# A change to a kernel

A Trainium2 kernel in raw Bass. Each change is traced through the code before it is run; then its result is given, and at the end why.

## The inputs

From the reference program:

~~~python
D_MODEL = 1024
BATCH = 1
SEQ = 256
DEPTH = 2
A_HEADS = 4
A_KEY_DIM = 128
A_VAL_DIM = 128
A_KEY_WIDTH = A_HEADS * A_KEY_DIM
A_WIDTH = A_HEADS * A_VAL_DIM
HGRN_CHUNK = 64
B_WIDTH = D_MODEL - A_WIDTH
B_BLOCKS = 8
B_BLOCK_DIM = B_WIDTH // B_BLOCKS
B_CONV = 4
RG_C = 8.0
C_HEADS = 16
C_HEAD_DIM = D_MODEL // C_HEADS
Q_BLOCK = 128
D_FF = 2816
FFN_CONV = 3
EPS = 1e-6
N_EVEN = (DEPTH + 1) // 2
N_ODD = DEPTH // 2
EVEN_SIZES = (A_KEY_WIDTH, A_KEY_WIDTH, A_WIDTH, A_WIDTH, B_WIDTH, B_WIDTH)
EVEN_IN = sum(EVEN_SIZES)
ODD_SIZES = (D_MODEL, D_MODEL, D_MODEL, C_HEADS)
ODD_IN = sum(ODD_SIZES)
N_MIXERS = 2
N_EVEN_2 = (DEPTH + 1) // 2
N_ODD_2 = DEPTH // 2
MLA_HEADS = 16
QK_NOPE = 64
QK_ROPE = 32
V_DIM = 64
Q_LORA = 384
KV_LORA = 256
MLA_IN = Q_LORA + KV_LORA + QK_ROPE
ROPE_THETA = 10000.0
NEG_INF = -1e30
S5_GROUP = 16
S5_GROUPS = D_MODEL // S5_GROUP
S5_STATE = 64
DT_MIN = 0.001
DT_MAX = 0.1
N_EXPERTS = 8
TOP_K = 2
D_FF_EXPERT = 3584
def setup_inputs(seed=0):
    out = dict(first_inputs(seed))
    for name, value in second_inputs(seed + 1).items():
        if name != "x":
            out[name + "_2"] = value
    return out
def setup_inputs(seed=0):
    import zlib
    import numpy as np
    out = dict(_drawn_inputs(seed))
    spreads = {}
    factors = {'hgrn_lb_logits': 4.924,
     'rg_ba': 8.0,
     'rg_bx': 8.0,
     'ffn_conv_b': 3.364,
     'mix_norm_2': 2.893,
     'mla_q_norm_2': 8.0,
     'mla_kv_norm_2': 5.224,
     's5_lambda_re_2': 64.0,
     's5_lambda_im_2': 26.824,
     's5_log_dt_2': 39.2,
     's5_b_re_2': 59.384,
     's5_b_im_2': 50.248,
     's5_c_re_2': 29.936,
     's5_c_im_2': 51.24,
     'ffn_norm_2': 3.825}
    for name, (base, spread) in spreads.items():
        noise = np.random.default_rng([zlib.crc32(name.encode()), seed]).standard_normal(out[name].shape)
        drawn = base * np.exp(spread * noise) if base else spread * noise
        out[name] = __import__('jax').numpy.asarray(drawn.astype(out[name].dtype))
    for name, factor in factors.items():
        out[name] = (out[name] * factor).astype(out[name].dtype)
    return out
~~~

## The kernel

This version passes the check below. Parts that the changes do not touch are left out, as marked.

~~~python
from contextlib import ExitStack
import numpy as np
import concourse.bass as bass
from concourse import mybir
P = 128
T = 256
D = 1024
KD = D // P
HEADS = 16
HD = D // HEADS
ROPE = 32
EPS = 1e-6
NEG = -1e30
A_HEADS = 4
CHUNK = 64
NCHUNK = T // CHUNK
RG_C = 8.0
RG_TILES = 4
FF = 2816
FF_TILES = FF // P
# ... lines 21 to 27 left out
UNIT_TILES = 6
WORK = 4
# ... lines 30 to 46 left out
LINEAR = {
# ... lines 48 to 52 left out
def phase_units(name):
    if name in LINEAR:
        tiles, k = LINEAR[name]
        per = UNIT_TILES if k == KD else tiles
        return [min(per, tiles - t) * k * P for t in range(0, tiles, per)]
    if name == "odd_v":
        return [KD * 512] * 2
    if name == "mla_uv":
        return [2 * D]
    return [SLOT] * (FF_TILES // FT_UNIT)
# ... lines 63 to 71 left out
TILE0, _t = {}, 0
for _name in LINEAR_ORDER:
    TILE0[_name] = _t
# ... lines 75 to 80 left out
NORMS = [("n0", 8), ("n1", 8), ("n2", 8), ("n3", 8), ("n4", 8), ("n5", 8), ("n6", 8), ("n7", 8),
# ... lines 82 to 88 left out
H0, Y0, _h, _t = {}, {}, 0, 0
for _name, _c in NORMS:
    if _name in PRE:
        H0[_name] = _h
# ... lines 93 to 98 left out
VEC = {}
# ... lines 100 to 109 left out
CST = {}
# ... lines 111 to 115 left out
class Order:
    def __init__(self, eng, sem):
        self.eng, self.sem, self.n = eng, sem, 0
    def mark(self, instruction):
        instruction.then_inc(self.sem, 1)
        self.n += 1
        return self.n
    def wait(self, n=None):
        self.eng.wait_ge(self.sem, self.n if n is None else n)
def build_program(nc, a):
    ctx = ExitStack()
    with ctx:
# ... lines 128 to 133 left out
        hT = sb("hT", [P, KD, T])
        sq = sb("sq", [P, KD, T])
        yT = sb("yT", [P, KD, T])
        mixT = sb("mixT", [P, KD, T])
        proj = sb("proj", [P, 20, T])
        vtok = sb("vtok", [P, 2, D])
        scr = sb("scr", [P, 38 * T])
        xbp = sb("xbp", [P, RG_TILES, T + 3])
        rgw = sb("rgw", [P, 2, RG_TILES, P])
# ... lines 143 to 146 left out
        ones = sb("ones", [P, P])
# ... lines 148 to 154 left out
        ident = cst[:, CST["ident"]:CST["ident"] + P]
# ... lines 156 to 159 left out
        before = cst[:, CST["before"]:CST["before"] + P]
        iota8 = cst[:, CST["iota8"]:CST["iota8"] + 8]
        def v(name, i, n=1):
            return vec[:, VEC[name] + i:VEC[name] + i + n]
        def part(start, tiles=1):
            return scr[:, start * T:(start + tiles) * T]
        ps = ctx.enter_context(nc.psum_tensor("ps", [P, 8, 512], F32))
        def acc(i):
# ... lines 168 to 173 stand in the diff
            return ps[:, 4 + f % 2 * 2 + k, 0:T]
        small_loaded = sem("small_loaded")
        x_loaded = sem("x_loaded")
        s5_loaded = sem("s5_loaded")
        slot_loaded = [sem(f"slot_loaded{i}") for i in range(SLOTS)]
        slot_free = sem("slot_free")
# ... lines 180 to 182 left out
        h_ready = sem("h_ready")
# ... lines 184 to 189 left out
        tile_ready = sem("tile_ready")
        tile_taken = sem("tile_taken")
# ... lines 192 to 199 left out
        mix_ready = sem("mix_ready")
        act_own, dve_own = sem("act_own"), sem("dve_own")
        hg = {n: sem("hg_" + n) for n in (
            "forget", "logf", "bcum", "decay", "exps", "gated", "vturned", "vtaken", "scores",
            "scopied", "masked", "kturned", "ktaken", "upd", "state", "out", "outtaken", "total",
            "root", "lbdiff", "lbexp")}
        rg = {n: sem("rg_" + n) for n in (
# ... lines 207 to 210 left out
        s5 = {n: sem("s5_" + n) for n in (
            "dt", "angle", "mag", "trig", "bbar", "bturned", "btaken", "steps", "turns", "phase", "sincos",
            "bu", "rotated", "turned", "sums", "state", "y", "ysum", "z")}
# ... lines 214 to 220 left out
        out_turned, out_taken, out_stored = sem("out_turned"), sem("out_taken"), sem("out_stored")
        kh, lf, bc, eb, en, ed = (part(4 * i, 4) for i in range(6))
        qd, kd, ku, oo, rr = lf, en, ed, kh, bc
# ... lines 224 to 233 stand in the diff
        negc = scr[0:HEADS, 4 * T:4 * T + 3 * P]
        mraw = part(0, 6).rearrange("p (a n) -> p a n", a=6)
        mnorm = part(6, 5).rearrange("p (a n) -> p a n", a=5)
# ... lines 237 to 245 left out
        ss, scs, sA, sB, sC, sD = zip(fours[1:7], (
            fours[7], proj[:, 16:20], mixT[:, 0:4], mixT[:, 4:8], proj[:, 8:12], proj[:, 12:16]))
# ... lines 248 to 269 left out
        def _(sp):
            sp.dma_start(proj[:, 0:8].rearrange("p a n -> p (a n)").rearrange(
                "p (g d) -> p g d", g=2), a["x"].rearrange("g p d -> p g d")).then_inc(x_loaded, 16)
            for dst, name in ((cst[:, :], "cst"), (vec[:, :], "vec"), (wf[:, :, :], "wf"),
                              (wr[:, :, :], "wr"), (rgw[:, :, :, :], "rgw"),
                              (pos_i[:, :], "positions")):
                sp.dma_start(dst, a[name]).then_inc(small_loaded, 16)
            for name in STREAM:
                sizes, u0, w = phase_units(name), UNIT0[name], a["w_" + name]
                def load(u, unit, name=name, sizes=sizes, w=w, u0=u0):
                    sp.wait_ge(slot_free, unit + u0 + 1)
# ... lines 281 to 298 left out
            for h in range(HALVES):
                sp.wait_ge(slot_free, SLOTS + max(n for n in range(len(LOADED))
# ... lines 301 to 312 left out
        def _(pool):
            pool.memset(ones[:, :], 1.0).then_inc(cleared, 1)
            pool.memset(xbp[:, :, 0:3], 0.0).then_inc(cleared, 1)
            pool.wait_ge(hg["scopied"], 2)
            pool.affine_select(out=sc, in_=sc, pattern=[[0, 16], [1, CHUNK]], base=0,
                               channel_multiplier=-1, compare_op=ALU.is_ge, fill=0.0
                               ).then_inc(hg["masked"], 1)
            def phase(q):
                if q >= 2:
                    pool.wait_ge(s5["state"], q - 1)
# ... lines 323 to 326 left out
                pool.tensor_tensor(sv, sv, ss[q % 2], ALU.subtract).then_inc(s5["phase"], 1)
# ... lines 328 to 337 left out
        def _(act):
            own = Order(act, act_own)
            def squares(name, src, ready, first, at_=0):
                for c in range(dict(NORMS)[name]):
                    act.wait_ge(ready, first + c + 1)
                    act.activation(sq[:, at_ + c], src[:, c], ACT.Square).then_inc(sq_ready, 1)
            def root(name):
# ... lines 345 to 348 left out
                act.activation(rms[:, :], sum_of(name), ACT.Sqrt, bias=EPS,
                               scale=1.0 / (P * dict(NORMS)[name])).then_inc(rms_ready, 1)
            def pre_norm(name):
                squares(name, xT, x_ready, (X_VERSION[name] - 1) * KD)
                root(name)
# ... lines 354 to 360 stand in the diff
                    if i < KD:
                        take(phase, i, yT[:, i])
                    if i:
                        act.wait_ge(tile_taken, TILE0[phase] + i)
                        act.activation(sq[:, i - 1], yT[:, i - 1], ACT.Square).then_inc(sq_ready, 1)
                root(name)
            def post_ffn_norm(no, name):
                for i in range(KD):
                    act.wait_ge(acc_ready, no * KD + i // 2 * 2 + 2)
# ... lines 370 to 423 stand in the diff
                def exponents(h):
                    act.wait_ge(at["max"], n0 + h + 1)
                    if h >= 4:
                        act.wait_ge(at["pturned"], n0 + h - 3)
                    act.activation(pbuf[h % 4][:, 0:P], ps[:, 4 + h % 4, 0:P], ACT.Exp,
                                   bias=stat[:, h, 3:4], scale=scale_of[kind],
                                   accum_out=stat[:, h, 5:6])
                    act.activation(pbuf[h % 4][:, P:3 * P], ps[:, 4 + h % 4, P:3 * P], ACT.Exp,
                                   bias=stat[:, h, 4:5], scale=scale_of[kind],
                                   accum_out=stat[:, h, 6:7]).then_inc(at["exp"], 1)
                def turned(p):
                    act.wait_ge(at["pturned"], n0 + 2 * p + 1)
# ... lines 436 to 439 left out
                def mixed(p):
                    act.wait_ge(at["out"], p0 + p + 1)
                    act.activation(mixT[:, p], ps[:, p % 2, 0:T], ACT.Copy).then_inc(mix_ready, 1)
# ... lines 443 to 452 left out
            def take_values(n0):
                for i in range(4):
                    act.wait_ge(at["vtile"], n0 + i + 1)
                    half, g = divmod(i, 2)
                    act.activation(vtok[:, g, half * 512:half * 512 + 512], ps[:, 2 * g + half, :],
                                   ACT.Copy).then_inc(at["vtaken"], 1)
            def fox():
                act.wait_ge(at["flog"], 1)
                act.activation(fz, acc(2)[0:HEADS], ACT.Identity,
                               bias=vec[0:HEADS, VEC["fox_bias"]:VEC["fox_bias"] + 1]
# ... lines 463 to 465 left out
                own.wait()
                own.mark(act.activation(fa, fa, ACT.Exp, scale=-1.0))
                own.wait()
                act.activation(fa, fa, ACT.Ln, bias=1.0).then_inc(at["logsig"], 1)
# ... lines 470 to 473 left out
            def feed_forward(phase, conv):
                layer = {"ffn0": 0, "ffn1": 1}.get(phase, 0)
                def hidden(j, f, i):
# ... lines 477 to 485 left out
                    bias = vec[:, bass.ds(VEC["ffn_conv_b"] + layer * 2 * FF_TILES + f, 1)]
# ... lines 487 to 506 left out
            def s5_parameters(k):
# ... lines 508 to 515 left out
                act.activation(s5p[:, COS], s5p[:, ABS], ACT.Sin, scale=-1.0,
                               bias=float(np.pi / 2)).then_inc(s5["trig"], 1)
# ... lines 518 to 541 left out
            def s5_mixer():
# ... lines 543 to 550 left out
                def sincos(q):
# ... lines 552 to 556 left out
                    act.activation(scs[q % 2], scs[q % 2], ACT.Sin, scale=-TWO_PI_SAFE,
                                   bias=float(np.pi / 2)).then_inc(s5["sincos"], 1)
# ... lines 559 to 655 left out
        def _(pe):
            def need(phase, u):
                n = UNIT0[phase] + u
                pe.wait_ge(slot_loaded[n % SLOTS], LOADED[n])
                return slots[n % SLOTS]
            def total(name, at_=0):
                tiles = dict(NORMS)[name]
# ... lines 663 to 669 left out
            def linear(phase, src, ready, first, some=None, ring=WORK, bank0=4):
                tiles, k = LINEAR[phase]
                per = UNIT_TILES if k == KD else tiles
                for i in some or range(tiles):
                    n = TILE0[phase] + i
                    if i % per == 0 or some:
                        w = need(phase, i // per)
                    if n >= ring:
                        pe.wait_ge(tile_taken, n - ring + 1)
                    for c in range(k):
                        if i == 0:
                            pe.wait_ge(ready, first + c + 1)
                        o = ((i % per) * k + c) * P
                        m = pe.matmul(ps[:, bank0 + n % ring, 0:T], w[:, o:o + P], src[:, c],
                                      start=c == 0, stop=c == k - 1, skip_group_check=True)
                    m.then_inc(tile_ready, 1)
                    if i % per == per - 1 or i == tiles - 1:
                        pe.wait_ge(tile_ready, n + 1)
                        pe.sem_inc(slot_free, 1)
            def feed_forward(phase):
# ... lines 690 to 702 left out
                def down(f, i, first=False, last=False):
# ... lines 704 to 712 left out
                    if half == FT_UNIT - 1 and not last:
                        m.then_inc(slot_free, 1)
                w = need(phase, 0)
                if phase == "ffn2":
                    pe.wait_ge(tile_taken, TILE0["mla_o"] + KD)
                for c in range(KD):
                    pe.wait_ge(h_ready, H0[LATE[phase]] + c + 1)
# ... lines 720 to 725 left out
                total(LATE[phase])
# ... lines 727 to 733 left out
                for f in range(8 * loops + 1, n_ft):
                    if f + 1 < n_ft:
                        up(f + 1, 0)
                    down(f, 0, last=f == n_ft - 1)
# ... lines 738 to 804 stand in the diff
                def scores(p):
                    if p >= 2:
                        pe.wait_ge(at["exp"], n0 + 2 * p - 2)
                    heads = (2 * p, 2 * p + 1)
                    products(heads)
                    for h in heads:
                        for c in (0, 2 * P):
                            m = pe.matmul(ps[:, 4 + h % 4, c:c + P], ident, mask, start=False,
                                          stop=True, skip_group_check=True)
                        m.then_inc(at["scores"], 1)
                def turn(h):
                    pe.wait_ge(at["prob"], n0 + h + 1)
# ... lines 817 to 822 left out
                def output(p):
                    pe.wait_ge(at["eventaken"], p0 + p + 1)
                    pe.wait_ge(at["oddtaken"], p0 + p + 1)
                    if p >= 2:
                        pe.wait_ge(mix_ready, mix_at[kind] + p - 1)
# ... lines 828 to 834 left out
                pe.wait_ge(at["vtaken"], 4 if kind == "fox" else 8)
# ... lines 836 to 852 left out
            def values(phase, src, k, n0):
                units = len(phase_units(phase))
                for half in range(2):
                    if half < units:
                        w = need(phase, half)
                    for g in range(2):
                        for c in range(k):
                            o = c * 512 if units == 2 else c * D + half * 512
                            m = pe.matmul(ps[:, 2 * g + half, :], src[:, c, g * P:(g + 1) * P],
                                          w[:, o:o + 512], start=c == 0, stop=c == k - 1,
                                          skip_group_check=True)
# ... lines 864 to 885 left out
            def mla():
# ... lines 887 to 903 left out
                def products(heads):
                    head_products(heads)
                    for qb in range(2):
                        for h in heads:
                            r = ROPE * (h % 4)
                            pe.matmul(ps[:, 4 + h % 4, qb * P:(2 * qb + 1) * P],
                                      proj[r:r + ROPE, 16 + h // 4, qb * P:(qb + 1) * P],
                                      kpe[r:r + ROPE, 0:(qb + 1) * P], start=False, stop=False,
                                      skip_group_check=True)
                attention("mla", products)
                linear("mla_o", mixT, mix_ready, mix0["mla_o"])
            def s5_mixer():
# ... lines 916 to 919 left out
                    pe.wait_ge(tile_taken, TILE0["s5_in"] + q + 1)
# ... lines 921 to 929 left out
                def outputs(q):
                    pe.wait_ge(s5["state"], q + 1)
                    if q >= 2:
                        pe.wait_ge(s5["ysum"], q - 1)
                    for j in range(4):
                        k = 32 * j
                        terms = [(r, x[q % 2]) for r, x in ((0, sA), (0, sC), (1, sB), (1, sD))]
                        for i, (r, x) in enumerate(terms):
                            m = pe.matmul(ps[k:k + 32, q % 2, 0:T], cT[:, r, q, k:k + 32],
                                          x[:, j], start=i == 0, stop=i == 3,
                                          skip_group_check=True)
                    m.then_inc(s5["y"], 1)
# ... lines 942 to 959 left out
            def router():
# ... lines 961 to 975 left out
                for g in range(2):
                    o = ps[:, 3, g * 8:g * 8 + 8]
                    pe.matmul(o, before, sel[:, g], start=True, stop=g == 0, skip_group_check=True)
                    if g:
                        pe.matmul(o, ones[:, :], sel[:, 0], start=False, stop=True,
                                  skip_group_check=True)
                for g in range(2):
                    m = pe.matmul(ps[:, 3, 16:24], ones[:, :], sel[:, g], start=g == 0, stop=g == 1,
                                  skip_group_check=True)
# ... lines 985 to 989 left out
            def experts_dense():
# ... lines 991 to 998 left out
                for b in range(4):
                    pe.matmul(ps[:, b, 0:1], ident, mask[:, 0:1], start=True, stop=False,
                              skip_group_check=True)
# ... lines 1002 to 1091 left out
            def experts():
                pe.sem_inc(moe_free, HALVES)
# ... lines 1094 to 1101 left out
            pe.sem_inc(slot_free, SLOTS)
# ... lines 1103 to 1105 left out
            xin = proj[:, 0:8].rearrange("p a n -> p (a n)")
            for c in range(KD):
                for g in range(2):
                    m = pe.transpose(acc(c)[:, g * P:(g + 1) * P],
                                     xin[:, g * D + c * P:g * D + (c + 1) * P], ident)
# ... lines 1111 to 1117 stand in the diff
            feed_forward("ffn0")
            total("n3")
            total("n4")
            fox()
            linear("odd_out", mixT, mix_ready, mix0["odd_out"])
            total("n5")
            feed_forward("ffn1")
            total("n7")
# ... lines 1126 to 1131 left out
            pe.wait_ge(h_ready, H0["mf"] + KD)
# ... lines 1133 to 1139 left out
        def _(dve):
            own = Order(dve, dve_own)
            def step(instruction):
                own.mark(instruction)
                own.wait()
            def scale_tile(name, c, src, dst, gain):
                dve.scalar_tensor_tensor(out=dst, in0=src, scalar=gain, in1=rstd[:, :],
                                         op0=ALU.mult, op1=ALU.mult
                                         ).then_inc(h_ready if name in H0 else y_scaled, 1)
            def gain_tile(name, c, gain, i0):
                dve.wait_ge(x_ready, (X_VERSION[name] - 1) * KD + c + 1)
                dve.tensor_scalar(hT[:, c], xT[:, c], v(gain, i0 + c), None, ALU.mult
                                  ).then_inc(h_ready, 1)
# ... lines 1153 to 1157 left out
            def pre_norm(name, src, dst, gain, i0):
                reciprocal(name)
                for c in range(dict(NORMS)[name]):
                    scale_tile(name, c, src[:, c], dst[:, c], v(gain, i0 + c))
            def post_norm(name, i0, src=None, late=None):
                reciprocal(name)
                for c in range(KD + 2 if late else KD + 1):
# ... lines 1165 to 1168 left out
                    if c < KD:
                        scale_tile(name, c, yT[:, c] if src is None else src(c), yT[:, c],
                                   v("norm_gains", i0 + c))
                    if c:
                        dve.wait_ge(y_scaled, Y0[name] + c)
# ... lines 1174 to 1182 stand in the diff
                dve.wait_ge(hg["forget"], 4)
                own.mark(dve.tensor_scalar(kh, proj[:, 4:8].rearrange("p a n -> p (a n)"), -1.0, 1.0,
                                           ALU.mult, ALU.add))
                dve.wait_ge(hg["logf"], 1)
                for h in range(A_HEADS):
                    dve.tensor_tensor_scan(bc[:, h * T:(h + 1) * T], chunk_mask,
                                           lf[:, h * T:(h + 1) * T], 0.0, ALU.mult, ALU.add
                                           ).then_inc(hg["bcum"], 1)
                dve.wait_ge(hg["bcum"], 4)
                b3 = bc.rearrange("p (n c) -> p n c", c=CHUNK)
# ... lines 1193 to 1232 stand in the diff
                    for h in range(A_HEADS):
# ... lines 1234 to 1241 stand in the diff
                step(dve.tensor_tensor_scan(gi_.rearrange("p a n -> p (a n)"),
# ... lines 1243 to 1249 stand in the diff
                    step(dve.reciprocal(rr[:, t], rr[:, t]))
# ... lines 1251 to 1257 stand in the diff
                def maximum(h):
                    dve.wait_ge(at["scores"], n0 + h + 1)
                    step(dve.tensor_reduce(stat[:, h, 0:3], ps[:, 4 + h % 4, 0:3 * P].rearrange(
# ... lines 1261 to 1265 left out
                def normalize(h):
                    dve.wait_ge(at["exp"], n0 + h + 1)
# ... lines 1268 to 1272 left out
                def turned(p):
                    dve.wait_ge(at["pturned"], n0 + 2 * p + 2)
# ... lines 1275 to 1298 left out
            def feed_forward(phase, conv):
# ... lines 1300 to 1305 left out
                def convolve(j, f, half, buf, done, count):
                    p = (gnorm, vnorm)[half][j % 2]
                    dve.scalar_tensor_tensor(out=buf[:, 1:T], in0=p[:, 0:T - 1],
                                             scalar=taps(1, f, half), in1=buf[:, 1:T],
                                             op0=ALU.mult, op1=ALU.add).then_inc(conv_step, 1)
                    dve.wait_ge(conv_step, count)
                    dve.scalar_tensor_tensor(out=buf[:, 2:T], in0=p[:, 0:T - 2],
                                             scalar=taps(0, f, half), in1=buf[:, 2:T],
                                             op0=ALU.mult, op1=ALU.add).then_inc(done, 1)
# ... lines 1315 to 1596 left out
            dve.wait_ge(rg["softplus"], 1)
            step(dve.tensor_tensor(tiny[:, SPM, 0:4], tiny[:, SPM, 0:4], tiny[:, SPL, 0:4], ALU.add))
            dve.tensor_scalar(tiny[:, SP4, 0:4], tiny[:, SPM, 0:4], RG_C / 2, None, ALU.mult
                              ).then_inc(rg["rate"], 1)
            dve.tensor_scalar(tiny[:, SP8, 0:4], tiny[:, SPM, 0:4], -RG_C, None, ALU.mult
                              ).then_inc(rg["rate"], 1)
# ... lines 1603 to 1627 left out
def linear_units(w, sizes):
    flat = weight_tiles(w).reshape(P, -1)
    out, at = np.zeros((len(sizes), P, max(sizes)), w.dtype), 0
    for i, n in enumerate(sizes):
        out[i, :, :n] = flat[:, at:at + n]
        at += n
    return out
def ffn_units(gate, up, down):
    n = gate.shape[1] // (FT_UNIT * P)
    out = np.empty((n, P, 3, FT_UNIT * KD * P), gate.dtype)
    for k, w in enumerate((gate, up)):
        out[:, :, k] = w.reshape(KD, P, n, FT_UNIT, P).transpose(2, 1, 3, 0, 4).reshape(n, P, -1)
    out[:, :, 2] = down.reshape(n, FT_UNIT, P, D).transpose(0, 2, 1, 3).reshape(n, P, -1)
    return out.reshape(n, P, SLOT)
def columns(x):
    return x.reshape(-1, P).T
# ... lines 1644 to 1650 stand in the diff
    f["w_odd_v"] = odd[:, 2 * D:3 * D].reshape(KD, P, 2, 512).transpose(2, 1, 0, 3).reshape(2, P, -1)
    f["wf"] = odd[:, 3 * D:].reshape(KD, P, HEADS).transpose(1, 0, 2)
    f["w_odd_out"] = linear_units(i["odd_w_out"][0], phase_units("odd_out"))
# ... lines 1654 to 1659 left out
    f["w_mla_in"] = linear_units(np.concatenate([w[:, :n]] + [w[:, n:]] * 4, 1),
                                 phase_units("mla_in"))
    w = i["mla_w_uq_2"][0].reshape(Q_LORA, HEADS, HD + ROPE)
    f["w_mla_uq"] = linear_units(np.concatenate(
# ... lines 1664 to 1735 left out
~~~

## The check

Each version is built for the chip and then run in the instruction-level simulator with its race detector on. The run must end, and the outputs must be finite and agree with the reference within bounds. A version can fail by a data race, a semaphore race, a deadlock, NaN or inf, wrong values, a read of memory that it has not written, or a refusal by the build. The simulator fills memory that was never written with NaN and refuses most reads of bytes that still belong to an earlier tile.

## Change 1, to the kernel above

~~~diff
--- before.py
+++ after.py
@@ -168,6 +168,10 @@
             return ps[:, i // 2, (i % 2) * T:(i % 2) * T + T]
         def work(i):
             return ps[:, 4 + i % WORK, 0:T]
+        def even_tile(i):
+            return ps[:, 6 + i % 2, 0:T]
+        def gate(j, k):
+            return ps[:, 4 + k, (j % 2) * T:(j % 2) * T + T]
         def sum_of(name):
             return ps[:, 4, 0:T] if name in ("n3", "n7") else acc(0)
         def pair(f, k):
@@ -224,10 +228,10 @@
         st = part(24, 6)
         vt = vtok[0:CHUNK].rearrange("p a (b n) -> p (a b) n", n=P)
         kt = yT[0:CHUNK].rearrange("p a (b n) -> p (a b) n", n=P)
-        sc = hT[0:CHUNK, 0:4].rearrange("p a n -> p (a n)")
+        sc = proj[0:CHUNK, 4:8].rearrange("p a n -> p (a n)")
         xc = part(30, 4).rearrange("p (a n) -> p a n", a=4)
         rm = part(34, 4).rearrange("p (a n) -> p a n", a=4)
-        ra, gr_, gi_ = hT[:, 4:8], mixT[:, 4:8], sq[:, 4:8]
+        ra, gr_, gi_ = proj[:, 8:12], mixT[:, 4:8], sq[:, 4:8]
         gbuf, vbuf, hid = ([part(4 * k + i) for i in range(4)] for k in range(3))
         gnorm, vnorm = ([part(24 + 2 * k + i) for i in range(2)] for k in range(2))
         cum, fz, fa = (scr[0:HEADS, i * T:(i + 1) * T] for i in range(3))
@@ -354,7 +358,8 @@
             def take(phase, i, dst, func=ACT.Copy, **kw):
                 n = TILE0[phase] + i
                 act.wait_ge(tile_ready, n + 1)
-                src = ps[:, 2 + n % 2, 0:T] if phase == "s5_in" else work(n)
+                src = (ps[:, 2 + n % 2, 0:T] if phase == "s5_in" else
+                       even_tile(i) if phase == "even_in" else work(n))
                 act.activation(dst, src, func, **kw).then_inc(tile_taken, 1)
             def post_linear_norm(phase, name):
                 for i in range(KD + 1):
@@ -370,54 +375,68 @@
                     act.activation(sq[:, i], acc(i), ACT.Square).then_inc(sq_ready, 1)
                 root(name)
             def hgrn_rglru():
+                def gates(j):
+                    for k, (dst, bias) in enumerate(((gr_, "rg_ba"), (gi_, "rg_bx"))):
+                        act.wait_ge(rg["product"], 2 * j + k + 1)
+                        act.activation(dst[:, j], gate(j, k), ACT.Sigmoid, bias=v(bias, j)
+                                       ).then_inc(rg["gates"], 1)
+                def outputs(b):
+                    act.wait_ge(hg["out"], b + 1)
+                    act.activation(oo[:, b * 512:(b + 1) * 512], ps[:, 2 + b, :], ACT.Copy
+                                   ).then_inc(hg["outtaken"], 1)
+                    act.activation(sq[:, 2 * b:2 * b + 2].rearrange("p a n -> p (a n)"),
+                                   ps[:, 2 + b, :], ACT.Square).then_inc(hg["outtaken"], 1)
                 for i in range(4):
-                    take("even_in", i, proj[:, i], ACT.Silu)
-                for i in range(4, 8):
-                    take("even_in", i, proj[:, i], ACT.Sigmoid)
-                for i in range(8, 12):
-                    take("even_in", i, proj[:, i])
-                for i in range(12, 16):
-                    take("even_in", i, proj[:, i], ACT.Sigmoid)
+                    take("even_in", i, proj[:, 4 + i], ACT.Sigmoid)
+                take("even_in", 4, proj[:, 8])
                 act.wait_ge(hg["forget"], 4)
                 act.activation(lf, proj[:, 4:8].rearrange("p a n -> p (a n)"), ACT.Ln
                                ).then_inc(hg["logf"], 1)
-                for i in range(16, 20):
-                    take("even_in", i, xbp[:, i - 16, 3:3 + T])
+                take("even_in", 5, proj[:, 9])
+                take("even_in", 6, proj[:, 10])
                 act.wait_ge(hg["bcum"], 4)
                 act.activation(eb, bc, ACT.Exp).then_inc(hg["exps"], 1)
                 act.activation(en, bc, ACT.Exp, scale=-1.0).then_inc(hg["exps"], 1)
+                take("even_in", 7, proj[:, 11])
                 act.wait_ge(hg["decay"], 1)
                 act.activation(ed, ed, ACT.Exp).then_inc(hg["exps"], 1)
-                for i in range(20, 24):
-                    take("even_in", i, proj[:, i - 4], ACT.Gelu_apprx_tanh)
-                for b in range(2):
-                    act.wait_ge(hg["scores"], b + 1)
-                    act.activation(sc[:, b * 512:(b + 1) * 512], ps[0:CHUNK, b, :], ACT.Copy
-                                   ).then_inc(hg["scopied"], 1)
-                for j in range(RG_TILES):
-                    for k, (dst, bias) in enumerate(((gr_, "rg_ba"), (gi_, "rg_bx"))):
-                        act.wait_ge(rg["product"], 2 * j + k + 1)
-                        act.activation(dst[:, j], work(2 * j + k), ACT.Sigmoid, bias=v(bias, j)
-                                       ).then_inc(rg["gates"], 1)
+                for i in range(8, 12):
+                    take("even_in", i, xbp[:, i - 8, 3:3 + T])
+                gates(0)
+                gates(1)
+                take("even_in", 12, proj[:, 0], ACT.Silu)
+                gates(2)
+                gates(3)
                 act.wait_ge(rg["rate"], 2)
                 act.wait_ge(rg["gates"], 2 * RG_TILES)
                 for j in range(RG_TILES):
                     act.activation(rm[:, j], gr_[:, j], ACT.Tanh, scale=tiny[:, SP4, j:j + 1]
                                    ).then_inc(rg["decay"], 1)
+                take("even_in", 13, proj[:, 1], ACT.Silu)
+                take("even_in", 14, proj[:, 2], ACT.Silu)
                 for j in range(RG_TILES):
                     act.activation(ra[:, j], gr_[:, j], ACT.Exp, scale=tiny[:, SP8, j:j + 1]
                                    ).then_inc(rg["decay"], 1)
+                take("even_in", 15, proj[:, 3], ACT.Silu)
                 act.wait_ge(rg["square"], 1)
                 act.activation(rm, rm, ACT.Sqrt).then_inc(rg["root"], 1)
+                take("even_in", 16, proj[:, 12], ACT.Sigmoid)
                 for b in range(2):
-                    act.wait_ge(hg["out"], b + 1)
-                    act.activation(oo[:, b * 512:(b + 1) * 512], ps[:, 5 + b, :], ACT.Copy
-                                   ).then_inc(hg["outtaken"], 1)
-                    act.activation(sq[:, 2 * b:2 * b + 2].rearrange("p a n -> p (a n)"),
-                                   ps[:, 5 + b, :], ACT.Square).then_inc(hg["outtaken"], 1)
+                    act.wait_ge(hg["scores"], b + 1)
+                    act.activation(sc[:, b * 512:(b + 1) * 512], ps[0:CHUNK, b, :], ACT.Copy
+                                   ).then_inc(hg["scopied"], 1)
+                for i in range(17, 20):
+                    take("even_in", i, proj[:, i - 4], ACT.Sigmoid)
+                outputs(0)
+                take("even_in", 20, proj[:, 16], ACT.Gelu_apprx_tanh)
+                outputs(1)
+                take("even_in", 21, proj[:, 17], ACT.Gelu_apprx_tanh)
+                for b in range(2):
                     act.wait_ge(hg["total"], b + 1)
-                    act.activation(rr[:, b * 512:(b + 1) * 512], ps[:, b, :], ACT.Sqrt, bias=EPS,
+                    act.activation(rr[:, b * 512:(b + 1) * 512], ps[:, 4 + b, :], ACT.Sqrt, bias=EPS,
                                    scale=1.0 / P).then_inc(hg["root"], 1)
+                for i in range(22, 24):
+                    take("even_in", i, proj[:, i - 4], ACT.Gelu_apprx_tanh)
             def attention(kind):
                 n0 = at0[kind]
                 p0 = n0 // 2
@@ -738,67 +757,103 @@
                 pe.wait_ge(acc_ready, KD * (list(FFN).index(phase) + 1))
                 pe.sem_inc(slot_free, 1)
             def hgrn_rglru():
-                pe.wait_ge(tile_taken, 12)
-                for n in range(16):
-                    h, c = divmod(n, 4)
-                    m = pe.transpose(ps[0:CHUNK, n // 4, (n % 4) * P:(n % 4 + 1) * P],
-                                     proj[:, 8 + h, c * CHUNK:(c + 1) * CHUNK], ident)
-                    if n % 4 == 3:
-                        m.then_inc(hg["vturned"], 1)
-                pe.wait_ge(hg["gated"], 2)
-                pe.wait_ge(hg["vtaken"], 4)
-                for n in range(16):
-                    t = slice(n * CHUNK, (n + 1) * CHUNK)
-                    m = pe.matmul(ps[0:CHUNK, n // 8, (n % 8) * CHUNK:(n % 8 + 1) * CHUNK],
-                                  kd[:, t], qd[:, t], start=True, stop=True, skip_group_check=True)
-                    if n % 8 == 7:
-                        m.then_inc(hg["scores"], 1)
-                pe.wait_ge(tile_taken, 24)
-                for j in range(RG_TILES):
+                tiles = LINEAR["even_in"][0]
+                def project(i):
+                    if i % UNIT_TILES == 0:
+                        project.w = need("even_in", i // UNIT_TILES)
+                    if i >= 2:
+                        pe.wait_ge(tile_taken, i - 1)
+                    for c in range(KD):
+                        if i == 0:
+                            pe.wait_ge(h_ready, H0["n0"] + c + 1)
+                        o = (i % UNIT_TILES * KD + c) * P
+                        m = pe.matmul(even_tile(i), project.w[:, o:o + P], hT[:, c], start=c == 0,
+                                      stop=c == KD - 1, skip_group_check=True)
+                    m.then_inc(tile_ready, 1)
+                    if i % UNIT_TILES == UNIT_TILES - 1 or i == tiles - 1:
+                        pe.wait_ge(tile_ready, i + 1)
+                        pe.sem_inc(slot_free, 1)
+                def turn_values():
+                    pe.wait_ge(tile_taken, 8)
+                    for n in range(16):
+                        h, c = divmod(n, 4)
+                        m = pe.transpose(ps[0:CHUNK, n // 4, (n % 4) * P:(n % 4 + 1) * P],
+                                         proj[:, 8 + h, c * CHUNK:(c + 1) * CHUNK], ident)
+                        if n % 4 == 3:
+                            m.then_inc(hg["vturned"], 1)
+                def turn_keys():
+                    pe.wait_ge(hg["gated"], 2)
+                    for n in range(16):
+                        if n % 4 == 0:
+                            pe.wait_ge(hg["vtaken"], n // 4 + 1)
+                        m = pe.transpose(ps[0:CHUNK, n // 4, (n % 4) * P:(n % 4 + 1) * P],
+                                         ku[:, n * CHUNK:(n + 1) * CHUNK], ident)
+                        if n % 4 == 3:
+                            m.then_inc(hg["kturned"], 1)
+                def updates():
+                    pe.wait_ge(hg["ktaken"], 4)
+                    for c in range(3):
+                        for h in range(A_HEADS):
+                            m = pe.matmul(ps[:, 1 + c, h * P:(h + 1) * P], kt[:, 4 * h + c, :],
+                                          vt[:, 4 * h + c, :], start=True, stop=True,
+                                          skip_group_check=True)
+                        m.then_inc(hg["upd"], 1)
+                def gate_products(j):
                     pe.wait_ge(rg["conv"], j + 1)
+                    if j >= 2:
+                        pe.wait_ge(rg["gates"], 4)
                     for k in range(2):
-                        if 2 * j + k >= WORK:
-                            pe.wait_ge(rg["gates"], 2 * j + k - WORK + 1)
-                        pe.matmul(work(2 * j + k), rgw[:, k, j, :], xc[:, j], start=True, stop=True,
+                        pe.matmul(gate(j, k), rgw[:, k, j, :], xc[:, j], start=True, stop=True,
                                   skip_group_check=True).then_inc(rg["product"], 1)
-                pe.wait_ge(hg["gated"], 3)
-                pe.wait_ge(rg["gates"], 2 * RG_TILES)
-                for n in range(16):
-                    m = pe.transpose(ps[0:CHUNK, 4 + n // 4, (n % 4) * P:(n % 4 + 1) * P],
-                                     ku[:, n * CHUNK:(n + 1) * CHUNK], ident)
-                    if n % 4 == 3:
-                        m.then_inc(hg["kturned"], 1)
-                pe.wait_ge(hg["ktaken"], 4)
-                for c in range(3):
-                    for h in range(A_HEADS):
-                        m = pe.matmul(ps[:, 2 + c, h * P:(h + 1) * P], kt[:, 4 * h + c, :],
-                                      vt[:, 4 * h + c, :], start=True, stop=True,
+                def scores():
+                    pe.wait_ge(hg["gated"], 3)
+                    pe.wait_ge(hg["state"], 9)
+                    for n in range(16):
+                        t = slice(n * CHUNK, (n + 1) * CHUNK)
+                        m = pe.matmul(ps[0:CHUNK, n // 8, (n % 8) * CHUNK:(n % 8 + 1) * CHUNK],
+                                      kd[:, t], qd[:, t], start=True, stop=True,
                                       skip_group_check=True)
-                    m.then_inc(hg["upd"], 1)
-                pe.wait_ge(hg["masked"], 1)
-                def head_sums(b):
-                    pe.wait_ge(hg["outtaken"], 2 * b + 2)
-                    pe.matmul(ps[:, b, :], ones[:, :],
-                              sq[:, 2 * b:2 * b + 2].rearrange("p a n -> p (a n)"), start=True,
-                              stop=True, skip_group_check=True).then_inc(hg["total"], 1)
-                for b in range(2):
+                        if n % 8 == 7:
+                            m.then_inc(hg["scores"], 1)
+                def outputs(b):
+                    pe.wait_ge(hg["masked"], 1)
                     for c in range(NCHUNK):
-                        if c:
-                            pe.wait_ge(hg["state"], (1, 5, 9)[c - 1])
                         for h in (2 * b, 2 * b + 1):
                             n = 4 * h + c
                             t = slice(n * CHUNK, (n + 1) * CHUNK)
-                            o = ps[:, 5 + b, (h % 2) * T + c * CHUNK:(h % 2) * T + (c + 1) * CHUNK]
+                            o = ps[:, 2 + b, (h % 2) * T + c * CHUNK:(h % 2) * T + (c + 1) * CHUNK]
                             m = pe.matmul(o, vt[:, n, :], sc[:, t], start=True, stop=c == 0,
                                           skip_group_check=True)
                             if c:
                                 k = (c - 1) * 512 + h * P
                                 m = pe.matmul(o, st[:, k:k + P], qd[:, t], start=False, stop=True,
                                               skip_group_check=True)
-                        if b == 1 and c == 1:
-                            head_sums(0)
                     m.then_inc(hg["out"], 1)
-                head_sums(1)
+                def head_sums(b):
+                    pe.wait_ge(rg["gates"], 2 * RG_TILES)
+                    pe.wait_ge(hg["outtaken"], 2 * b + 2)
+                    pe.matmul(ps[:, 4 + b, :], ones[:, :],
+                              sq[:, 2 * b:2 * b + 2].rearrange("p a n -> p (a n)"), start=True,
+                              stop=True, skip_group_check=True).then_inc(hg["total"], 1)
+                for i in range(tiles):
+                    project(i)
+                    if i == 8:
+                        turn_values()
+                    if i == 9:
+                        turn_keys()
+                    if i == 11:
+                        updates()
+                        gate_products(0)
+                        gate_products(1)
+                    if i == 12:
+                        gate_products(2)
+                        gate_products(3)
+                    if i == 16:
+                        scores()
+                    if i in (18, 19):
+                        outputs(i - 18)
+                    if i in (20, 21):
+                        head_sums(i - 20)
             def attention(kind, products):
                 n0 = at0[kind]
                 p0 = n0 // 2
@@ -1111,7 +1166,6 @@
                 m.then_inc(x_turned, 1)
             pe.wait_ge(x_ready, KD)
             total("n0")
-            linear("even_in", hT, h_ready, H0["n0"])
             hgrn_rglru()
             linear("even_out", mixT, mix_ready, mix0["even_out"])
             total("n1")
@@ -1174,9 +1228,19 @@
                         dve.tensor_tensor(xT[:, c - 1], xT[:, c - 1], yT[:, c - 1], ALU.add
                                           ).then_inc(x_ready, 1)
             def hgrn_rglru():
-                t0 = TILE0["even_in"]
+                def convolve(j):
+                    dve.wait_ge(tile_taken, 8 + j + 1)
+                    step(dve.tensor_scalar(xc[:, j], xbp[:, j, 3:3 + T], v("rg_conv_w", 12 + j),
+                                           v("rg_conv_b", j), ALU.mult, ALU.add))
+                    for k in (2, 1, 0):
+                        m = dve.scalar_tensor_tensor(
+                            out=xc[:, j], in0=xbp[:, j, k:k + T], scalar=v("rg_conv_w", 4 * k + j),
+                            in1=xc[:, j], op0=ALU.mult, op1=ALU.add)
+                        if k:
+                            step(m)
+                    m.then_inc(rg["conv"], 1)
                 for h in range(A_HEADS):
-                    dve.wait_ge(tile_taken, t0 + 4 + h + 1)
+                    dve.wait_ge(tile_taken, h + 1)
                     dve.tensor_scalar(proj[:, 4 + h], proj[:, 4 + h], tiny[:, OML, h:h + 1],
                                       tiny[:, LB, h:h + 1], ALU.mult, ALU.add
                                       ).then_inc(hg["forget"], 1)
@@ -1193,40 +1257,24 @@
                 dve.tensor_tensor(ed.rearrange("p (n c) -> p n c", c=CHUNK),
                                   b3[:, :, CHUNK - 1:CHUNK].to_broadcast([P, 16, CHUNK]), b3,
                                   ALU.subtract).then_inc(hg["decay"], 1)
+                own.wait()
+                dve.wait_ge(hg["exps"], 2)
+                dve.tensor_tensor(kd, kh, en, ALU.mult).then_inc(hg["gated"], 1)
                 dve.wait_ge(hg["exps"], 3)
-                dve.tensor_tensor(qd, proj[:, 0:4].rearrange("p a n -> p (a n)"), eb, ALU.mult
-                                  ).then_inc(hg["gated"], 1)
-                own.wait()
-                dve.tensor_tensor(kd, kh, en, ALU.mult).then_inc(hg["gated"], 1)
                 dve.tensor_tensor(ku, kh, ed, ALU.mult).then_inc(hg["gated"], 1)
-                for j in range(RG_TILES):
-                    dve.wait_ge(tile_taken, t0 + 16 + j + 1)
-                    step(dve.tensor_scalar(xc[:, j], xbp[:, j, 3:3 + T], v("rg_conv_w", 12 + j),
-                                           v("rg_conv_b", j), ALU.mult, ALU.add))
-                    for k in (2, 1, 0):
-                        m = dve.scalar_tensor_tensor(
-                            out=xc[:, j], in0=xbp[:, j, k:k + T], scalar=v("rg_conv_w", 4 * k + j),
-                            in1=xc[:, j], op0=ALU.mult, op1=ALU.add)
-                        if k:
-                            step(m)
-                    m.then_inc(rg["conv"], 1)
                 for b in range(4):
                     dve.wait_ge(hg["vturned"], b + 1)
                     dve.tensor_copy(vt[:, 4 * b:4 * b + 4, :].rearrange("p a n -> p (a n)"),
                                     ps[0:CHUNK, b, :]).then_inc(hg["vtaken"], 1)
+                convolve(0)
                 for b in range(4):
                     dve.wait_ge(hg["kturned"], b + 1)
                     dve.tensor_copy(kt[:, 4 * b:4 * b + 4, :].rearrange("p a n -> p (a n)"),
-                                    ps[0:CHUNK, 4 + b, :]).then_inc(hg["ktaken"], 1)
-                dve.wait_ge(rg["decay"], 2 * RG_TILES)
-                step(dve.scalar_tensor_tensor(out=rm, in0=ra, scalar=1.0, in1=rm, op0=ALU.add,
-                                              op1=ALU.mult))
-                step(dve.tensor_scalar(ra, rm, -1.0, 1.0, ALU.mult, ALU.add))
-                dve.scalar_tensor_tensor(out=rm, in0=ra, scalar=1.0, in1=rm, op0=ALU.add,
-                                         op1=ALU.mult).then_inc(rg["square"], 1)
-                step(dve.tensor_tensor(xc, xc, gi_, ALU.mult))
+                                    ps[0:CHUNK, b, :]).then_inc(hg["ktaken"], 1)
+                for j in range(1, RG_TILES):
+                    convolve(j)
                 dve.wait_ge(hg["upd"], 1)
-                dve.tensor_copy(st[:, 0:512], ps[:, 2, :]).then_inc(hg["state"], 1)
+                dve.tensor_copy(st[:, 0:512], ps[:, 1, :]).then_inc(hg["state"], 1)
                 for c in (1, 2):
                     dve.wait_ge(hg["upd"], c + 1)
                     dve.wait_ge(hg["state"], 4 * c - 3)
@@ -1234,8 +1282,19 @@
                         n, last = c * 512 + h * P, h * T + c * CHUNK + CHUNK - 1
                         dve.scalar_tensor_tensor(
                             out=st[:, n:n + P], in0=st[:, n - 512:n - 512 + P],
-                            scalar=eb[:, last:last + 1], in1=ps[:, 2 + c, h * P:(h + 1) * P],
+                            scalar=eb[:, last:last + 1], in1=ps[:, 1 + c, h * P:(h + 1) * P],
                             op0=ALU.mult, op1=ALU.add).then_inc(hg["state"], 1)
+                dve.wait_ge(rg["gates"], 2 * RG_TILES)
+                own.mark(dve.tensor_tensor(xc, xc, gi_, ALU.mult))
+                dve.wait_ge(tile_taken, 16)
+                dve.tensor_tensor(qd, proj[:, 0:4].rearrange("p a n -> p (a n)"), eb, ALU.mult
+                                  ).then_inc(hg["gated"], 1)
+                dve.wait_ge(rg["decay"], 2 * RG_TILES)
+                step(dve.scalar_tensor_tensor(out=rm, in0=ra, scalar=1.0, in1=rm, op0=ALU.add,
+                                              op1=ALU.mult))
+                step(dve.tensor_scalar(ra, rm, -1.0, 1.0, ALU.mult, ALU.add))
+                dve.scalar_tensor_tensor(out=rm, in0=ra, scalar=1.0, in1=rm, op0=ALU.add,
+                                         op1=ALU.mult).then_inc(rg["square"], 1)
                 dve.wait_ge(rg["root"], 1)
                 own.mark(dve.memset(ra[:, :, 0:1], 0.0))
                 step(dve.tensor_tensor(xc, xc, rm, ALU.mult))
@@ -1243,7 +1302,6 @@
                                             ra.rearrange("p a n -> p (a n)"),
                                             xc.rearrange("p a n -> p (a n)"), 0.0, ALU.mult,
                                             ALU.add))
-                own.mark(dve.tensor_tensor(mixT[:, 4:8], gi_, proj[:, 16:20], ALU.mult))
                 for h in range(A_HEADS):
                     t = slice(h * T, (h + 1) * T)
                     dve.wait_ge(hg["root"], h // 2 + 1)
@@ -1251,7 +1309,11 @@
                     step(dve.scalar_tensor_tensor(out=oo[:, t], in0=oo[:, t], scalar=v("hgrn_norm", h),
                                                   in1=rr[:, t], op0=ALU.mult, op1=ALU.mult))
                     dve.tensor_tensor(mixT[:, h], oo[:, t], proj[:, 12 + h], ALU.mult
-                                      ).then_inc(mix_ready, 5 if h == A_HEADS - 1 else 1)
+                                      ).then_inc(mix_ready, 1)
+                for j in range(RG_TILES):
+                    dve.wait_ge(tile_taken, 20 + j + 1)
+                    dve.tensor_tensor(mixT[:, 4 + j], gi_[:, j], proj[:, 16 + j], ALU.mult
+                                      ).then_inc(mix_ready, 1)
             def attention(kind):
                 n0 = at0[kind]
                 p0 = n0 // 2
@@ -1644,7 +1706,9 @@
 def layouts(i):
     f = {}
     f["x"] = i["x"].reshape(2, P, D)
-    f["w_even_in"] = linear_units(i["even_w_in"][0], phase_units("even_in"))
+    q, forget, values, gates, xb, yb = np.split(i["even_w_in"][0], 6, axis=1)
+    f["w_even_in"] = linear_units(np.concatenate([forget, values, xb, q, gates, yb], 1),
+                                  phase_units("even_in"))
     f["w_even_out"] = linear_units(i["even_w_out"][0], phase_units("even_out"))
     odd = i["odd_w_in"][0]
     f["w_odd_qk"] = linear_units(odd[:, :2 * D], phase_units("odd_qk"))
~~~

### Trace

1. The diff, hunk by hunk.
 - `even_tile(i)` takes banks 6 and 7. `gate(j, k)` takes bank 4+k, column half j%2.
 - `sc` moves from hT to `proj[0:CHUNK, 4:8]`, and `ra` moves to `proj[:, 8:12]`.
 - `take` reads `even_tile(i)` for even_in.
 - The ACT list is reordered: forget, values, xb, q, gates, yb. Output reads move to banks 2 and 3, totals to banks 4 and 5.
 - PE replaces `linear("even_in")` with `project(i)` and interleaves turns (banks 0 to 3), updates (1 to 3), gate products (4, 5), scores (0, 1), outputs (2, 3) and head sums (4, 5).
 - DVE moves convolve, the kd/ku/qd order and the state copies, and splits the last mix increment of 5 into single ones.
 - `layouts` permutes the columns of the weight.

2. Does the weight order match its users? The concatenation is [forget, values, xb, q, gates, yb], four tiles each. ACT sends tiles 0-3 to proj 4-7 with Sigmoid, 4-7 to proj 8-11, 8-11 to xbp, 12-15 to proj 0-3 with Silu, 16-19 to proj 12-15 with Sigmoid, and 20-23 to proj 16-19 with Gelu. These are the old destinations and functions. Values agree.

3. The ring of two. `project(i)` does `pe.wait_ge(tile_taken, i - 1)` from i=2. Tile 2 needs tile 0 taken, tile 12 needs tile 10, and tile 23 needs tile 21. ACT takes tiles in ascending order, so each count names the right tile. The absolute count assumes that even_in starts at tile 0, as the old `pe.wait_ge(tile_taken, 12)` did. Unit indices 0, 6, 12 and 18 call `need`, and 5, 11, 17 and 23 free a slot.

4. Can the interleaving deadlock? At i=8 PE needs tile_taken 8. ACT's take 7 needs forget 4 and bcum 4, which come from tiles 0-3. At i=9 `gated` 2 needs exps 3, which ACT gives after take 7. `convolve(0)` needs tile_taken 9, and project 8 precedes the turn.
 At i=11 the updates need ktaken 4, given before `convolve(1)`. Products 0 and 1 need conv 2, so tile_taken 10. Products 2 and 3, at i=12, need gates 4, which ACT gives before take 12.
 DVE's qd needs tile_taken 16. ACT reaches take 15 before its wait on `square`, so DVE can go on to square. At i=16 the scores need gated 3 and state 9, both available. Outputs(0) at i=18 needs masked, after ACT's copies that precede take 17. Head sums at 20 need outtaken 2, and at 21 outtaken 4, which follows take 20. No cycle.

5. Reused SBUF. `sc` overwrites the forget values: ACT's Ln finished before logf, and DVE's kh read is covered by `own.wait()` before kd. Scores wait for gated 3, and ACT copies after scores, so both readers are closed. `ra` overwrites the values: DVE sees vturned 4 before conv 1, and ACT sees products after conv, so the transposes are done. qd overwrites lf after `dve.wait_ge(hg["bcum"], 4)`. oo overwrites kh only after outputs, behind gated 3.
 `xc *= gi_` waits for all eight gates, so PE has finished reading xc. `mixT[:, 4 + j]` overwrites gr_ after decay 8. hT is no longer overwritten while projections still read it.

6. Banks 0 to 3. Values are turned into banks 0-3. Keys reuse bank b only after vtaken b+1. Updates use banks 1-3 after ktaken 4. Scores use 0 and 1 after state 9, so DVE has left bank 1. Outputs use 2 and 3, with state 9 already passed, so the update reads there are over. Each reader waits for the last write of its whole bank: vturned at n%4==3, scores at n%8==7, out after all chunks. Bank order is kept.

7. Banks 4 and 5, first trip. `gate(0, 0)` is bank 4 columns 0:256, and `gate(1, 0)` is bank 4 columns 256:512. k=1 does the same in bank 5. Is ACT's read of one half ordered against PE's write of the other?
 PE issues gate_products(0), incrementing product to 1 and 2. Then gate_products(1) waits only for `rg["conv"]` 2, because `if j >= 2` skips the gates wait. ACT's `gates(0)` waits for product 1 and reads bank 4 on all 128 partitions.
 PE's write for j=1 needs conv 2 and nothing from ACT. ACT's read needs product 1 and nothing of product 3. DVE's convolve(1) waits for tile_taken 10, which lies before gates(0) in ACT's order, so it carries no later ACT read either. Nothing orders the two.

8. Does half a bank suffice as separation? The Trainium skill (PSUM, bank collisions) says that a TensorE write and a ScalarE read of one bank × quadrant collide even at disjoint columns, and that guards must go by bank. Both accesses span all four quadrants of bank 4, so this is a bank conflict. The old code put products in `work(2*j+k)`, four different banks, and reused one only after its gate was taken.

9. Later trips. For j=2 PE waits for gates 4, so all reads of j=0 and 1 are over. For j=3 it waits again for gates 4, already met, while ACT's `gates(2)` reads bank 4 after product 5. The write of `gate(3, 0)` is unordered with that read. Timing does not save it: conv 4 may be complete before gates 4 arrives, so PE can issue products 5 to 8 back to back while ACT starts on product 5. This pair is the likelier real overlap.

10. Remaining places. Head sums wait for gates 8 before writing banks 4 and 5. The even_out tiles follow: tile 24 in bank 4 waits for mix_ready 1, which is behind root 1. Tile 25 in bank 5 is behind mix_ready 8, hence root 2. Tile 26 in bank 6 waits for tile_taken 23, and tile 27 for 24. Mix increments sum to 8, in the order of c. No engine gets an illegal operand: GpSimd touches only SBUF, and the matmuls stay within a bank.

11. Weighing. Values, counts and waits hold, and no cycle was found. The one fault is step 7 and step 9: PE writes half of bank 4 or 5 while ACT may read the other half, with no semaphore between. `acc_ready, no * KD + i // 2 * 2 + 2`, which waits for both halves of a bank, is the guard that the gate reads lack. The forecast is a PSUM bank conflict reported as a data race; the residual doubt is whether the detector judges disjoint columns by bank.

Verdict before the run: it fails with a data race (chance of passing: 25 in 100).

### Result

The version failed with a data race.

~~~text
PsumBankConflict: PSUM bank conflict (core 0): Activation READ(ps) and the earlier PE WRITE(ps) both use PSUM bank 4, partitions 0-31, and nothing orders them: the earlier instruction is PE instruction #167 and engine Activation is only synchronized with PE instructions through #165.
Prior Instruction I-2123 :  PE Matmult wait:S[rg_conv]>=2 out=[dt.float32@ps_set+2304:[[4096, 128], [1, 256]]] in=[dt.float32@scr_set+7936:[[9728, 128], [1, 256]], dt.float32@rgw_set+128:[[1024, 128], [1, 128]]] start_tensor_calc=True stop_tensor_calc=True tile_size=(128, 128) tile_position=(0, 0)  update:S[rg_product]++1
Current Instruction I-473 : ACT Activation wait:S[rg_product]>=1 out=[dt.float32@mixT_set+1024:[[2048, 128], [1, 256]]] in=[dt.float32@ps_set+2048:[[4096, 128], [1, 256]], dt.float32@vec_set+100:[[615, 128], [1, 1]], 1, 0] func=ActivationFunctionType.Sigmoid  update:S[rg_gates]++1
~~~

## Trying a fix

Steps 7 to 9 found it. Activation I-473, waiting only for `rg_product` 1, reads `gate(0, 0)` at 2048; PE I-2123, #167, writes `gate(1, 0)` at 2304, the other half of bank 4. Each bank's reads must follow both writes of its pair, also for j=2 and 3.

~~~diff
--- before.py
+++ after.py
@@ -378,5 +378,5 @@
                 def gates(j):
                     for k, (dst, bias) in enumerate(((gr_, "rg_ba"), (gi_, "rg_bx"))):
-                        act.wait_ge(rg["product"], 2 * j + k + 1)
+                        act.wait_ge(rg["product"], 4 * (j // 2) + k + 3)
                         act.activation(dst[:, j], gate(j, k), ACT.Sigmoid, bias=v(bias, j)
                                        ).then_inc(rg["gates"], 1)
~~~

The waits become 3 and 4 for j=0 and 1, and 7 and 8 for j=2 and 3, the last write of each bank in its pair. `gates(0)` now needs conv 2, after tile 9; `gates(2)` needs conv 4, after tile 11. ACT has taken those tiles by then, and products 5 to 8 need only gates 4 from the first pair, so no cycle appears. The remaining risk is a second fault hidden later in the reordered code. Chance of passing: 87 in 100.

The patched version passed the check.

The run confirms the cause in the simulator (not run on a chip). The patch cures the fault, giving up the overlap of a pair's early gate reads with its later products. The run did not test the second pair's waits alone. "Each bank's reads must follow both writes of its pair" is too strong: PE could instead wait for the first read before the second write. The printed code shows no further place to mend.

## Why change 1 failed

The Trainium skill's PSUM page gives the rule: accesses by two engines to one bank × quadrant need ordering even at disjoint columns.

On a chip, an actual overlap raises `PSUM_COLLISION`, and the read mostly returns wrong data (not run). The old kernel put the products in `work(2 * j + k)`, four separate banks, each reused only after its gate was counted.

The trace in hindsight. Step 7 decided it, and step 8 supplied the rule by bank. The first result settles step 11's doubt whether disjoint columns are judged by bank: they are.

Step 9's second pair, `gate(3, 0)` against `gates(2)`, is real in the code and is not named by the message. It is absent in the patched version, where `gates(2)` waits for product 7 before it reads bank 4. Its "likelier real overlap" is a timing guess. Step 3's tile origin of zero and step 10's `mix_ready 1` rest on left-out tables, and the patched version's pass supports them in the simulator.

To carry over. When a change packs tiles of successive trips into halves of one PSUM bank, check that, in every 32-partition quadrant that both touch, each read of one half is ordered, one way or the other, against the write of the other half, and that the next trip's write waits for all earlier reads there.
